# A change to a kernel

A Trainium2 kernel in raw Bass. Each change is traced through the code before it is run; then its result is given, and at the end why.

## The inputs

From the reference program:

~~~python
D_MODEL = 1024
BATCH = 1
SEQ = 256
DEPTH = 2
HGRN_HEADS = 4
HGRN_DIM = 128
HGRN_WIDTH = HGRN_HEADS * HGRN_DIM
RET_HEADS = 4
RET_DIM = 128
RET_WIDTH = RET_HEADS * RET_DIM
SWA_Q_HEADS = 8
SWA_KV_HEADS = 2
SWA_DIM = 64
SWA_Q_WIDTH = SWA_Q_HEADS * SWA_DIM
SWA_KV_WIDTH = SWA_KV_HEADS * SWA_DIM
WINDOW = 128
SWA_BLOCK = 128
N_BRANCHES = 3
CHUNK = 64
ROPE_THETA = 10000.0
N_MEM = 256
X_HEADS = 4
X_DIM = D_MODEL // X_HEADS
PEER_HEADS = 8
PEER_N_KEYS = 128
PEER_N_EXPERTS = PEER_N_KEYS * PEER_N_KEYS
PEER_TOPK = 16
PEER_QDIM = 256
PEER_HALF = PEER_QDIM // 2
PEER_TOK_BLOCK = 128
EPS = 1e-6
NEG_BIG = -1e30
TINY = 1e-30
IN_SIZES = (HGRN_WIDTH,) * 4 + (RET_WIDTH,) * 4 + (SWA_Q_WIDTH, SWA_KV_WIDTH, SWA_KV_WIDTH, N_BRANCHES * D_MODEL)
IN_COLS = int(sum(IN_SIZES))
IN_SPLITS = tuple(int(c) for c in np.cumsum(IN_SIZES)[:-1])
kernel_name = 'hybrid_hgrn2_retnet_swa_peer'
_drawn_inputs = setup_inputs
def setup_inputs(seed: int = 0) -> dict:
    key = jax.random.key(seed)
    ks = jax.random.split(key, 24)
    f32 = jnp.float32
    nrm = lambda k, shape, scale: jax.random.normal(k, shape, f32) * scale
    gain = lambda k, shape: 1.0 + 0.02 * jax.random.normal(k, shape, f32)
    offset = jax.random.randint(ks[2], (BATCH, 1), 0, 4096, dtype=jnp.int32)
    positions = offset + jnp.arange(SEQ, dtype=jnp.int32)[None, :]
    return {
        'x': nrm(ks[0], (BATCH, SEQ, D_MODEL), 1.0),
        'mem': nrm(ks[1], (BATCH, N_MEM, D_MODEL), 1.0),
        'positions': positions,
        'ln_mix': gain(ks[3], (DEPTH, D_MODEL)),
        'w_in': nrm(ks[4], (DEPTH, D_MODEL, IN_COLS), D_MODEL ** -0.5),
        'lb_param': nrm(ks[5], (DEPTH, HGRN_WIDTH), 1.0),
        'hgrn_norm': gain(ks[6], (DEPTH, HGRN_WIDTH)),
        'swa_sinks': nrm(ks[7], (DEPTH, SWA_Q_HEADS), 0.5),
        'w_br_hgrn': nrm(ks[8], (DEPTH, HGRN_WIDTH, D_MODEL), HGRN_WIDTH ** -0.5),
        'w_br_ret': nrm(ks[9], (DEPTH, RET_WIDTH, D_MODEL), RET_WIDTH ** -0.5),
        'w_br_swa': nrm(ks[10], (DEPTH, SWA_Q_WIDTH, D_MODEL), SWA_Q_WIDTH ** -0.5),
        'w_out': nrm(ks[11], (DEPTH, D_MODEL, D_MODEL), D_MODEL ** -0.5),
        'ln_xq': gain(ks[12], (DEPTH, D_MODEL)),
        'ln_xkv': gain(ks[13], (DEPTH, D_MODEL)),
        'w_xq': nrm(ks[14], (DEPTH, D_MODEL, D_MODEL), D_MODEL ** -0.5),
        'w_xk': nrm(ks[15], (DEPTH, D_MODEL, D_MODEL), D_MODEL ** -0.5),
        'w_xv': nrm(ks[16], (DEPTH, D_MODEL, D_MODEL), D_MODEL ** -0.5),
        'w_xo': nrm(ks[17], (DEPTH, D_MODEL, D_MODEL), D_MODEL ** -0.5),
        'ln_ffn': gain(ks[18], (DEPTH, D_MODEL)),
        'peer_wq': nrm(ks[19], (DEPTH, D_MODEL, PEER_HEADS * PEER_QDIM), D_MODEL ** -0.5),
        'peer_keys': nrm(ks[20], (DEPTH, 2, PEER_HEADS, PEER_N_KEYS, PEER_HALF), PEER_HALF ** -0.5),
        'peer_u': nrm(ks[21], (DEPTH, PEER_N_EXPERTS, D_MODEL), D_MODEL ** -0.5),
        'peer_v': nrm(ks[22], (DEPTH, PEER_N_EXPERTS, D_MODEL), PEER_HEADS ** -0.5),
        'ln_final': gain(ks[23], (D_MODEL,)),
    }
def setup_inputs(seed=0):
    import zlib
    import numpy as np
    out = dict(_drawn_inputs(seed))
    spreads = {}
    factors = {'swa_sinks': 4.165, 'ln_xq': 3.651, 'ln_xkv': 3.042, 'ln_final': 2.904}
    for name, (base, spread) in spreads.items():
        noise = np.random.default_rng([zlib.crc32(name.encode()), seed]).standard_normal(out[name].shape)
        drawn = base * np.exp(spread * noise) if base else spread * noise
        out[name] = jnp.asarray(drawn.astype(out[name].dtype))
    for name, factor in factors.items():
        out[name] = (out[name] * factor).astype(out[name].dtype)
    return out
~~~

## The kernel

This version passes the check below. Parts that the changes do not touch are left out, as marked.

~~~python
from contextlib import ExitStack
import numpy as np
import concourse.bass as bass
from concourse import mybir
ALU = mybir.AluOpType
ACT = mybir.ActivationFunctionType
AX = mybir.AxisListType
F32 = mybir.dt.float32
F32R = mybir.dt.float32r
BF16 = mybir.dt.bfloat16
I32 = mybir.dt.int32
U32 = mybir.dt.uint32
P = 128
D = 1024
KC = D // P
T = 256
NT = T // P
DEPTH = 2
EPS = 1e-6
TINY = 1e-30
NEG_BIG = -1e30
HEADS = 4
SWA_DIM = 64
N_MEM = 256
XH = 4
PH = 8
TOPK = 16
NK = 128
SLOTS = 4
AHEAD = 96
BATCH = 4
CHUNK = 16
CHUNKS = T // CHUNK
BATCHES = T // BATCH
GB = 8
# ... lines 36 to 42 stand in the diff
G_BR0, G_LATE, G_BR1, G_BR2 = 15, 16, 17, 18
G_BR = (G_BR0, G_BR1, G_BR2)
G_OUT, G_XK, G_XQ, G_XV, G_XO = 19, 21, 23, 25, 27
G_WQ = 29
G_AHEAD = 33
G_MAIN = G_AHEAD + AHEAD // SLOTS
N_MAIN = (NK - AHEAD) // 2
G_TAIL = G_MAIN + N_MAIN
N_TAIL = AHEAD // SLOTS
GROUPS = G_TAIL + N_TAIL
T_RQ, T_RV, T_RG, T_SQ, T_SKV, T_HF, T_HQ, T_HI, T_HG, T_GATE = 0, 8, 12, 16, 20, 24, 28, 32, 36, 40
T_LATE = 64
T_BR = (60, 68, 72)
T_OUT, T_XK, T_XQ, T_XV, T_XO, T_WQ, TILES = 76, 84, 92, 100, 108, 116, 132
P_RV, P_SV, P_HI, P_XV, PAIRS = 0, 2, 3, 5, 9
SQUARES = KC + KC + KC // 2
GATES_OF = (0, KC, 2 * KC)
LEVELS = (0, 1, 2, 4, 8, 16, 32, 64, 128)
CHAIN = 146
def lay_constants():
    f = np.float32
    lin = np.arange(64, dtype=f) * (f(1) / f(63))
    lin[-1] = 1
    ret = (10000.0 ** (-lin.astype(np.float64))).astype(f)
    swa = (10000.0 ** (-np.arange(0, SWA_DIM, 2) / SWA_DIM)).astype(f)
# ... lines 68 to 95 left out
def build(nc, a):
    ctx = ExitStack()
    with ctx:
        def sb(name, shape, dt=F32):
            return ctx.enter_context(nc.sbuf_tensor(name, shape, dt))
        sems = {}
        def sem(name):
            if name not in sems:
                sems[name] = ctx.enter_context(nc.semaphore(name))
            return sems[name]
# ... lines 106 to 108 left out
        w_lo = sb("w_lo", [P, SLOTS, D], F32R)
        h_r = sb("h_r", [P, 2, KC, T], F32R)
        with nc.sbuf_tensor("o_r", [P, 6144], F32R) as o_r:
            pass
        o_f = sb("o_f", [P, 6144])
        freq = sb("freq", [P, 2])
        ident = sb("ident", [P, P])
        iota = sb("iota", [P, P], BF16)
        iota_f = sb("iota_f", [P, P])
        ones = sb("ones", [P, P])
        zeros = sb("zeros", [P, P], BF16)
        smalls = sb("smalls", [P, DEPTH, 44])
        small = sb("small", [P, 44])
        gains = {"mix": 0, "xq": 8, "xkv": 16, "ffn": 24}
        hgain = small[:, 32:36]
        sink = small[:, 36:44]
        lower_all = sb("lower_all", [P, DEPTH, HEADS])
        low = sb("low", [P, HEADS])
        oml = sb("oml", [P, HEADS])
        gfin = sb("gfin", [P, KC])
        eps_pair = sb("eps", [P, 2])
        eps, spare = eps_pair[:, 0:1], eps_pair[:, 1:2]
        rinv = sb("rinv", [P, T])
        minv = sb("minv", [P, N_MEM])
        negm = sb("negm", [P, 8])
# ... lines 134 to 139 stand in the diff
            v = of[:, at:at + n]
            if of is arena and dt is not F32:
                v = v.bitcast(dt)
            if len(shape) == 1:
                return v
            names = "abcd"[:len(shape)]
            return v.rearrange(f"p ({' '.join(names)}) -> p {' '.join(names)}",
                               **{k: n for k, n in zip(names, shape)})
        rq = part(0, HEADS, T)
        rk = part(1024, HEADS, T)
        rtmp = part(2048, HEADS, T)
        st = part(3072, HEADS, 3 * P)
        rv = part(4608, NT, 512)
        rg = part(5632, HEADS, T)
        rgs = part(6656, HEADS, T)
        hf = part(7680, HEADS, T)
        hq = part(8704, HEADS, T)
        hi = part(9728, NT, 512)
        hg = part(10752, HEADS, T)
        wqk = part(11776, 5, T)
        wtmp = part(13056, 5, T)
        wv = part(14336, NT, P)
        gates = part(14592, 24, T)
        decay = part(20736, HEADS, 3 * P)
        level_mask = part(22272, 7, P, dt=I32)
# ... lines 165 to 182 left out
        span = part(2048, 4 * T)
        small_f = part(8704, 4 * T)
        hgo = part(2048, HEADS, T)
        square = part(14592, KC, T)
        h = part(16640, KC, T)
        xq = part(0, KC, T)
        xp = part(2048, 8, N_MEM)
        xpt = part(4096, XH, 2, T)
        mem = part(24832, KC, N_MEM)
        kT = part(11776, KC, N_MEM)
        xv = part(18688, NT, D)
        keys = part(20736, 2 * PH, NK)
        actv = part(0, AHEAD, T)
        kscore = part(10240, 2, NT, SLOTS, NK)
        pq = part(14336, 2 * SLOTS, T)
        cand = part(16640, PH, TOPK * TOPK)
        candw = part(18688, PH, TOPK * TOPK)
        hot = part(20736, P, TOPK, dt=BF16)
        cidx = part(21760, PH, TOPK, dt=U32)
        cij = part(21888, 2, P, dt=U32)
        cijb = part(22144, 2, P, dt=BF16)
        cbest = part(22272, NT, PH, TOPK)
        gsum = part(22528, NT, PH)
        work = part(22784, NT, SLOTS, NK)
        best = part(23808, NT, PH, 2, TOPK)
# ... lines 208 to 216 stand in the diff
        product = part(24576, T)
        lbp = part(P, DEPTH, HEADS)
        branch_r = [part(0, 3, HEADS, T, of=o_r), part(3072, 3, HEADS, T, of=o_r)]
        mn_r = [part(0, KC, N_MEM, of=o_r), part(2048, KC, N_MEM, of=o_r)]
        xo_r = mn_r
        hr = [h_r[:, 0], h_r[:, 1]]
# ... lines 223 to 228 stand in the diff
            return bank[:, b:b + banks, :].rearrange("p b n -> p (b n)").rearrange(pattern, **k)
        def tile_out(n):
            return bank[:, 4 + n % 2, 0:T]
        def batches_of(q):
            n = BATCHES // MIXED
            return range(min(n, q * n // (WOVEN - 2)), min(n, (q + 1) * n // (WOVEN - 2)))
        def bc(ap, axis, n):
            s = list(ap.shape)
            s.insert(axis, n)
            return ap.unsqueeze(axis).to_broadcast(s)
        def loaded(eng, g, s):
            eng.wait_ge(sem(f"slot{s}_loaded"), (g + 1) * 16)
        def used(eng, g, s):
            eng.wait_ge(sem(f"slot{s}_used"), g + 2)
        block = ctx.enter_context(nc.Block())
        @block.sync
        def _(sp):
            sp.dma_start(lbp, a["lb"]).then_inc(sem("lb_loaded"), 16)
            for k in range(0, KC, 2):
                sp.dma_start(x[:, k:k + 2, :], a["x"][:, k:k + 2, :]).then_inc(sem(f"x{k}_loaded"), 16)
            for dst, src in ((smalls[:, :, :], a["small"]), (freq[:, :], a["c_freq"]), (ident[:, :], a["c_ident"]),
                             (iota_f[:, :], a["c_iota"]), (gfin[:, :], a["gfin"])):
                sp.dma_start(dst, src).then_inc(sem("consts"), 16)
            def load(g, s):
                sp.dma_start(ring[:, s, :], a["stream"][bass.ds(g * SLOTS + s, 1)].rearrange("a p n -> (a p) n")
# ... lines 254 to 259 left out
            with sp.Fori(0, DEPTH) as l:
                def gate_tile(j, parity):
                    sp.wait_ge(sem("multiplied"), l * NK + j * GB - GB)
                    sp.dma_start(gate_tiles[:, parity], a["gates"][:, :, bass.ds(j * GB, GB), :].rearrange("c p b t -> p c b t")
                                 ).then_inc(sem(f"gate{parity}_loaded"), 16)
# ... lines 265 to 267 left out
                with sp.Fori(1, G_MAIN + 1) as g:
                    refills(g)
                for parity in range(2):
                    sp.wait_ge(sem(f"gates_kept{parity}"), l * 128 + 144)
                sp.dma_start(gate_tiles[:, 0], a["gates"][:, :, 0:GB, :].rearrange("c p b t -> p c b t")
                             ).then_inc(sem("gate0_loaded"), 16)
                refills(G_MAIN + 1)
                sp.dma_start(gate_tiles[:, 1], a["gates"][:, :, GB:2 * GB, :].rearrange("c p b t -> p c b t")
                             ).then_inc(sem("gate1_loaded"), 16)
                with sp.Fori(0, N_MAIN // 8 - 1) as i:
                    for r in range(2):
                        for k in range(4):
                            refills(G_MAIN + 2 + 4 * r + k + i * 8)
# ... lines 281 to 286 left out
                with sp.Fori(0, N_TAIL // 4 - 1) as i:
                    for r in range(2):
                        refills(G_TAIL + 1 + r * 2 + i * 4, (0, 1))
                        gate_tile(N_MAIN // 4 + 1 + r + i * 2, 1 - r)
                        refills(G_TAIL + 1 + r * 2 + i * 4, (2, 3))
                        refills(G_TAIL + 2 + r * 2 + i * 4)
                refills(GROUPS - 3, (0, 1))
                gate_tile(NK // GB - 1, 1)
                refills(GROUPS - 3, (2, 3))
                refills(GROUPS - 2)
                refills(GROUPS - 1)
                refills(GROUPS)
            for k in range(0, KC, 2):
                sp.wait_ge(sem("final"), k + 2)
                sp.dma_start(a["out"][:, k:k + 2, :], h[:, k:k + 2, :]).then_inc(sem("stored"), 16)
            for s in range(1, SLOTS):
                sp.wait_ge(sem(f"slot{s}_loaded"), (DEPTH * GROUPS + 1) * 16)
            sp.wait_ge(sem("stored"), KC // 2 * 16)
        N_CONST = 5 * 16
        @block.gpsimd
        def _(pool):
            def low_part(g, s):
                pool.wait_ge(sem(f"high{s}"), g + 1)
                pool.tensor_tensor(w_lo[:, s, :], ring[:, s, :], w_hi[:, s, :], ALU.subtract
                                   ).then_inc(sem(f"low{s}"), 1)
            low_part(0, 0)
# ... lines 313 to 319 stand in the diff
        @block.tensor
        def _(pe):
            pe.wait_ge(sem("setup_dve"), 1)
            pe.sem_inc(sem("spread"), 2)
            for s in range(SLOTS):
                pe.sem_inc(sem(f"slot{s}_used"), 1)
            def rms_sums(src, chunks, ready, at, out):
                pe.wait_ge(ready, at)
                for k in range(chunks):
                    m = pe.matmul(out, ones[:, :], src[:, k, :], start=(k == 0), stop=(k == chunks - 1))
                return m
            def rms_pairs(at, b=6):
                for k in range(KC):
                    if k % 2 == 0:
                        pe.wait_ge(sem("squared"), at + k // 2 + 1)
                    m = pe.matmul(bank[:, b, 0:T], ones[:, :], square[:, k, :], start=(k == 0), stop=(k == KC - 1))
                m.then_inc(sem("summed"), 1)
            rms_pairs(0)
            pe.wait_ge(sem("consts"), N_CONST)
            with pe.Fori(0, DEPTH) as l:
                def ev(name, n=1, per=1):
                    pe.wait_ge(sem(name), l * per + n)
                def settle():
                    pe.sem_inc(sem("pe_settled"), 1)
                def wait_tile(g, s):
# ... lines 345 to 381 left out
                def groups(g0, count, n0, tile, src):
                    settle()
                    with pe.Fori(0, count) as i:
                        group(g0 + i, n0 + i * SLOTS, tile, src)
                settle()
                with pe.Fori(0, 2) as i:
# ... lines 388 to 515 left out
                with pe.Fori(0, 2) as i:
# ... lines 517 to 537 left out
                with pe.Fori(0, 2) as i:
# ... lines 539 to 556 left out
                def square_sum(k):
                    pe.wait_ge(sem("squared"), l * SQUARES + KC // 2 + KC + k + 1)
                    return pe.matmul(bank[:, 6, 0:T], ones[:, :],
                                     square[:, k, :] if isinstance(k, int) else
                                     square[:, bass.ds(k, 1), :].rearrange("p a t -> p (a t)"),
                                     start=False, stop=True, skip_group_check=True)
                pe.matmul(bank[:, 6, 0:T], zeros[:, :], bc(zeros[:, :], 1, 2), start=True, stop=True)
                with pe.Fori(0, 2) as i:
# ... lines 565 to 570 left out
                def key_scores(i, r):
                    pe.wait_ge(sem("bank_free"), l * TILES + T_WQ + (i * 2 + r + 1) * SLOTS + 2)
                    pe.wait_ge(sem("keys_out"), l * 4 + i * 2 + r + 1)
                    for t in range(NT):
                        for k in range(SLOTS):
                            m = pe.matmul(bank[:, 2 * r + t, k * P:(k + 1) * P],
                                          pq[:, r * SLOTS + k, t * P:(t + 1) * P],
                                          keys[:, bass.ds((i * 2 + r) * SLOTS + k, 1), :].rearrange("p a n -> p (a n)"),
# ... lines 579 to 582 left out
                with pe.Fori(0, 2) as i:
# ... lines 584 to 587 left out
                            if (r, k) == (1, 1):
                                key_scores(i, 0)
                    key_scores(i, 1)
                def up(g, s, b, parity):
                    wait_tile(g, s)
                    pe.wait_ge(sem("up_free"), l * NK + b + 1)
                    for k in range(KC):
                        m = product3(tile_out(parity), weights(s, k), [v[:, k, :] for v in hr], k == 0, k == KC - 1)
                    m.then_inc(sem(f"slot{s}_used"), 1)
                def up_group(i):
                    for s in range(SLOTS):
                        up(G_AHEAD + i, s, i * SLOTS + s, s)
                settle()
                with pe.Fori(0, PURE) as i:
                    up_group(i)
                def selection_turn(t):
                    ev("selected", t + 1, NT)
                    for n in range(3):
                        m = pe.transpose(bank[:, t, n * P:(n + 1) * P], sel[:, t, n, :], ident[:, :])
                    m.then_inc(sem("sel_turned"), 1)
                ev("keys_out", 6, 4)
                for t in range(NT):
                    selection_turn(t)
                    up(G_AHEAD + PURE, t, PURE * SLOTS + t, t)
                def spread(j, parity):
# ... lines 613 to 620 stand in the diff
                    for q in range(WOVEN):
                        for j in batches_of(q):
                            spread(i * (BATCHES // MIXED) + j, j % 2)
                        up(G_AHEAD + PURE + (q + 2) // SLOTS + i * (WOVEN // SLOTS), (q + 2) % SLOTS,
                           ALONE + q + i * WOVEN, q)
                ev("sel_turned_out", 2, 2)
                for b in range(4):
                    pe.matmul(bank[:, b, :], zeros[:, :], bc(zeros[:, :], 1, 4), start=True, stop=True)
                for q in range(ALONE + MIXED * WOVEN, AHEAD):
                    up(G_AHEAD + q // SLOTS, q % SLOTS, q, q)
                def down(g, s, n, parity):
                    wait_tile(g, s)
                    pe.wait_ge(sem("gated"), l * NK + n + 1)
                    for t in range(NT):
                        for u, v in ((0, 0), (1, 0), (0, 1)):
                            for half in range(2):
                                m = pe.matmul(bank[:, 2 * t + half, :], gated_r[v][:, parity, t * P:(t + 1) * P],
                                              (w_hi, w_lo)[u][:, s, half * 512:(half + 1) * 512],
                                              start=False, stop=True, skip_group_check=True)
                        m.then_inc(sem(f"slot{s}_used") if t else sem("down_half"), 1)
                settle()
                with pe.Fori(0, N_MAIN) as i:
                    for r in range(2):
                        up(G_MAIN + i, 2 * r, AHEAD + i * 2 + r, r)
                        down(G_MAIN + i, 2 * r + 1, i * 2 + r, r)
                settle()
                with pe.Fori(0, N_TAIL) as i:
# ... lines 648 to 660 left out
        def _(act):
            def high_part(g, s):
                loaded(act, g, s)
                act.activation(w_hi[:, s, :], ring[:, s, :], ACT.Copy).then_inc(sem(f"high{s}"), 1)
# ... lines 665 to 675 left out
            for parity in range(2):
                act.sem_inc(sem(f"gates_kept{parity}"), 16)
# ... lines 678 to 683 left out
            with act.Fori(0, DEPTH) as l:
# ... lines 685 to 691 left out
                def parts(src, dst, made, at, per, done):
                    ev(made, at, per)
                    act.activation(dst, src, ACT.Copy).then_inc(sem(done), 1)
# ... lines 695 to 706 left out
                def evac(g, s, dst):
                    used(act, l * GROUPS + g, s)
                    act.activation(dst, tile_out(s).rearrange("p (a t) -> p a t", a=dst.shape[1]), ACT.Copy
# ... lines 710 to 714 left out
                def evac_groups(g0, count, out):
                    with act.Fori(0, count) as i:
# ... lines 717 to 720 left out
                def by_feature(dst):
                    return lambda n: dst[:, bass.ds(n, 1), :]
                def evac_pair(g, s, pair, dst, cols=2 * P):
                    ev("token_half", pair + 1, PAIRS)
                    act.activation(dst(0), tile_out(0)[:, 0:cols], ACT.Copy).then_inc(sem("bank_free"), 1)
                    used(act, l * GROUPS + g, s)
                    act.activation(dst(1), tile_out(1)[:, 0:cols], ACT.Copy).then_inc(sem("bank_free"), 1)
# ... lines 728 to 730 left out
                def evac_tokens(g, pair, dst, n0=0):
                    for s in (0, 2):
                        evac_pair(g, s, pair + s // 2,
                                  lambda t: dst[:, t, bass.ds((n0 + s) * P, 2 * P)])
# ... lines 735 to 765 left out
                def window_turned(half):
                    ev("win_turned", half + 1, 2)
                    act.activation(wpt, bank[:, 0:4, 0:3 * P], ACT.Copy).then_inc(sem("win_turned_out"), 1)
                def window_out(half):
                    ev("win_summed", half + 1, 2)
                    p0 = half * SWA_DIM
                    act.activation(branch_r[0][p0:p0 + SWA_DIM, 1, :, :],
                                   pview(6, 2, "p (h t) -> p h t", h=4)[p0:p0 + SWA_DIM], ACT.Copy
# ... lines 774 to 818 left out
                def scores_across():
                    ev("level_scored", 9, 9)
                    act.activation(st[:, :, P:2 * P], bank[:, 2, :].rearrange("p (h t) -> p h t", h=HEADS), ACT.Copy
# ... lines 822 to 870 left out
                act.dma_start(keys, a["keys"][bass.ds(l, 1)].rearrange("a p g n -> (a p) g n")
# ... lines 872 to 880 left out
                with act.Fori(0, 2) as i:
                    evac_tokens(G_XV + i, P_XV + i * 2, xv, i * SLOTS)
                for hd in range(XH):
                    ev("x_turned", hd + 1, XH)
                    act.activation(xpt[:, hd], bank[:, hd, :].rearrange("p (c t) -> p c t", c=2), ACT.Copy
# ... lines 886 to 894 left out
                with act.Fori(0, 2) as i:
                    def scores_out(r):
                        act.wait_ge(sem("keys_scored"), l * 4 + i * 2 + r + 1)
                        act.wait_ge(sem("keys_read"), l * 4 + i * 2 + r + 1)
                        act.activation(kscore[:, r], bank[:, 2 * r:2 * r + 2, :].rearrange("p t (k n) -> p t k n", k=SLOTS),
                                       ACT.Copy).then_inc(sem("keys_out"), 1)
                    evac_group(G_WQ + i * 2, by_feature(pq))
                    for k in range(SLOTS):
                        evac(G_WQ + i * 2 + 1, k, by_feature(pq)(SLOTS + k))
                        if k == 1:
                            scores_out(0)
                    scores_out(1)
                def gelu(g, s, parity, slot):
                    used(act, l * GROUPS + g, s)
                    act.activation(actv[:, slot, :] if isinstance(slot, int) else
                                   actv[:, bass.ds(slot, 1), :].rearrange("p a t -> p (a t)"),
                                   tile_out(parity), ACT.Gelu).then_inc(sem("up_free"), 1)
                    high_part(l * GROUPS + g + 1, s)
                def gelu_group(i):
                    for s in range(SLOTS):
                        gelu(G_AHEAD + i, s, s, i * SLOTS + s)
                with act.Fori(0, PURE - 1) as i:
                    gelu_group(i)
                ev("cand_max", NT, NT)
                act.activation(cbest, cbest, ACT.Exp).then_inc(sem("cand_exp"), 1)
# ... lines 920 to 928 stand in the diff
                    act.wait_ge(sem("spread"), l * BATCHES + j + 3)
                    act.activation(chunk[:, :, at:at + BATCH],
                                   bank[:, 6 + parity, :].rearrange("p (t b) -> p b t", t=BATCH), ACT.Copy
                                   ).then_inc(sem("spread_free"), 1)
                per_chunk = CHUNK // BATCH
                with act.Fori(0, MIXED) as i:
                    for q in range(WOVEN):
                        for j in batches_of(q):
                            kept = sem(f"gates_kept{j // per_chunk % 2}")
                            chunk = stage[:, j // per_chunk % 2]
                            if j % per_chunk == 0:
                                act.wait_ge(kept, l * 128 + i * 64 + j // per_chunk // 2 * 16 + 16)
                            spread_out(i * (BATCHES // MIXED) + j, j % 2, chunk, j % per_chunk * BATCH)
                            if j % per_chunk == per_chunk - 1:
                                act.wait_ge(sem("spread_free"), l * BATCHES + i * (BATCHES // MIXED) + j + 3)
                                act.dma_start(a["gates"][bass.ds(i * (CHUNKS // MIXED) + j // per_chunk, 1)].rearrange(
                                    "c p b t -> (c p) b t"), chunk).then_inc(kept, 16)
                        gelu(G_AHEAD + PURE + (q + 2) // SLOTS + i * (WOVEN // SLOTS), (q + 2) % SLOTS, q,
                             ALONE + q + i * WOVEN)
                for q in range(ALONE + MIXED * WOVEN, AHEAD):
                    gelu(G_AHEAD + q // SLOTS, q % SLOTS, q, q)
                def gated_high(m, parity):
                    act.wait_ge(sem("multiplied"), l * NK + m + 1)
                    act.activation(gated_r[0][:, parity, :], product, ACT.Copy
                                   ).then_inc(sem("gated_high"), 1)
                gated_high(0, 0)
                with act.Fori(0, N_MAIN) as i:
                    for r in range(2):
                        gated_high(i * 2 + r + 1, 1 - r)
                        gelu(G_MAIN + i, 2 * r, r, TURN + i * 2 + r)
                        split_next(G_MAIN + i, 2 * r + 1)
# ... lines 960 to 965 left out
                with act.Fori(0, N_TAIL - 1) as i:
# ... lines 967 to 969 left out
                def y_out(t, half):
                    act.activation(y_rows[:, t, half * 512:(half + 1) * 512], bank[:, 2 * t + half, :], ACT.Copy
# ... lines 972 to 985 left out
        def _(dve):
            chained = [0]
            def link(ins):
                chained[0] += 1
                ins.then_inc(sem("setup_chain"), 1)
# ... lines 991 to 999 left out
            for d in range(DEPTH):
                link(dve.tensor_tensor(lower_all[:, d, :], lbp[:, d, :], top, ALU.subtract))
# ... lines 1002 to 1007 left out
            for d in range(DEPTH):
                link(dve.tensor_tensor(lbp[:, d, :], lbp[:, d, :], top, ALU.mult))
# ... lines 1010 to 1012 left out
            for d in range(DEPTH):
                link(dve.tensor_tensor(lower_all[:, d, :], lower_all[:, d, :], lbp[:, 0, :], ALU.subtract))
            dve.wait_ge(sem("consts"), N_CONST)
            link(dve.tensor_copy(iota[:, :], iota_f[:, :]))
            def scaled(n, gain, done, then=None):
# ... lines 1018 to 1020 left out
                for k in range(KC):
                    dve.scalar_tensor_tensor(h[:, k, :], x[:, k, :], gain[:, k:k + 1], rinv[:, :],
                                             ALU.mult, ALU.mult).then_inc(sem(done), 1)
# ... lines 1024 to 1027 left out
            with dve.Fori(0, DEPTH) as l:
                chained = [0]
                def link(ins):
                    chained[0] += 1
                    ins.then_inc(sem("chain"), 1)
# ... lines 1033 to 1039 left out
                def low_of(dst, src, hi, high, at, per, done):
                    ev(high, at, per)
                    dve.tensor_tensor(dst, src, hi, ALU.subtract).then_inc(sem(done), 1)
# ... lines 1043 to 1046 left out
                link(dve.tensor_copy(small[:, :], smalls[:, bass.ds(l, 1), :].rearrange("p a n -> p (a n)")))
                link(dve.tensor_copy(low[:, :], lower_all[:, bass.ds(l, 1), :].rearrange("p a n -> p (a n)")))
                link(dve.tensor_scalar(oml[:, :], low[:, :], -1.0, 1.0, ALU.mult, ALU.add))
# ... lines 1050 to 1059 left out
                for n in range(2):
                    link(dve.tensor_scalar(ang, posf, freq[:, n:n + 1], None, ALU.mult))
                    for dst, quarter in ((sinb, 0.0), (cosb, 0.25)):
                        link(dve.tensor_scalar(turn, ang, 1 / two_pi, quarter, ALU.mult, ALU.add))
                        link(dve.tensor_scalar(turn, turn, magic, None, ALU.add))
                        link(dve.tensor_scalar(turn, turn, magic, None, ALU.subtract))
                        link(dve.scalar_tensor_tensor(red, turn, -c1, ang, ALU.mult, ALU.add))
                        link(dve.scalar_tensor_tensor(red, turn, -c2, red, ALU.mult, ALU.add))
                        link(dve.scalar_tensor_tensor(red, turn, -c3, red, ALU.mult, ALU.add))
# ... lines 1069 to 1071 left out
                def rope(dst, rotated, tmp, n, tiles):
                    link(dve.tensor_tensor(tmp, rotated, bc(sinb[:, n, :], 1, tiles), ALU.mult))
                    link(dve.tensor_tensor(dst, dst, bc(cosb[:, n, :], 1, tiles), ALU.mult))
# ... lines 1075 to 1082 left out
                link(dve.tensor_tensor(rgs, rgs, rg, ALU.mult))
# ... lines 1084 to 1086 left out
                dve.tensor_tensor(st, bank[:, 0:4, 0:3 * P], decay, ALU.mult).then_inc(sem("ret_decayed"), 1)
# ... lines 1088 to 1092 left out
                link(dve.tensor_tensor(rrms, rrms, pview(6, 2, "p (h t) -> p h t", h=HEADS), ALU.mult))
                dve.tensor_tensor(rrms, rrms, rgs, ALU.mult).then_inc(sem("ret_out"), 1)
# ... lines 1095 to 1101 left out
                def window_softmax(half, between=None):
                    ev("win_scored", half + 1, 2)
                    link(dve.scalar_tensor_tensor(wp, bank[:, 0:4, 0:3 * P], SWA_DIM ** -0.5, bc(window, 1, 4),
                                                  ALU.mult, ALU.add))
                    link(dve.tensor_reduce(mx2[:, :, 0], wp[:, :, 0:P], AX.X, ALU.max))
                    link(dve.tensor_reduce(mx2[:, :, 1], wp[:, :, P:3 * P], AX.X, ALU.max))
                    sk = bc(sink[:, half * 4:half * 4 + 4], 2, 2)
                    link(dve.tensor_tensor(mx2, mx2, sk, ALU.max))
                    link(dve.tensor_tensor(esink[:, :].rearrange("p (j t) -> p j t", t=2), sk, mx2, ALU.subtract))
                    dve.tensor_scalar(negm[:, :], mx[:, :], -1.0, None, ALU.mult).then_inc(sem("win_max"), 1)
# ... lines 1112 to 1117 left out
                    link(dve.tensor_tensor(wp[:, :, 0:P], wp[:, :, 0:P], bc(rs2[:, :, 0], 2, P), ALU.mult))
                    dve.tensor_tensor(wp[:, :, P:3 * P], wp[:, :, P:3 * P], bc(rs2[:, :, 1], 2, 2 * P), ALU.mult
# ... lines 1120 to 1124 left out
                for hd in range(HEADS):
                    dve.tensor_scalar(c3d[:, hd, :], c3d[:, hd, :], oml[:, hd:hd + 1], low[:, hd:hd + 1],
                                      ALU.mult, ALU.add)
                    link(dve.tensor_scalar(k3d[:, hd, :], k3d[:, hd, :], oml[:, hd:hd + 1], None, ALU.mult))
                link(dve.tensor_scalar(cum, cum, TINY, None, ALU.max))
                link(dve.scalar_tensor_tensor(qin, hq.rearrange("p h t -> p (h t)"), P ** -0.5, qin, ALU.mult, ALU.mult))
                link(dve.tensor_scalar(small_f, cum, 2.0 ** -40, 2.0 ** 60, ALU.is_lt, ALU.mult))
                dve.scalar_tensor_tensor(cum, small_f, 1.0, cum, ALU.max, ALU.mult).then_inc(sem("forget"), 1)
                dve.sem_inc(sem("level_ready"), 1)
                def log_sums():
                    ev("log_forget")
                    link(dve.scalar_tensor_tensor(cum, small_f, float(-60 * np.log(2.0) / 2.0 ** 60), cum,
                                                  ALU.mult, ALU.add))
# ... lines 1138 to 1141 left out
                def span_of(m):
                    c = halves(cum, m)
                    dve.tensor_tensor(halves(span, m)[:, :, 0, :], bc(c[:, :, 0, m - 1], 2, m), c[:, :, 0, :],
                                      ALU.subtract).then_inc(sem("span_ready"), 1)
                def take_level(i):
                    ev("level_scored", i + 1, 9)
                    if i == 0:
                        return dve.tensor_tensor(st2, scored, bc(bc(ident[:, :], 1, 2), 1, HEADS), ALU.mult)
                    settle()
                    return dve.copy_predicated(st2, bc(bc(level_mask[:, i - 1, :], 1, 2), 1, HEADS), scored)
# ... lines 1152 to 1160 left out
                for i, m in enumerate(LEVELS):
# ... lines 1162 to 1166 left out
                    dve.tensor_tensor(halves(left, m)[:, :, 0, :], halves(kin, m)[:, :, 0, :],
                                      halves(span, m)[:, :, 0, :], ALU.mult)
                    link(dve.tensor_tensor(halves(right, m)[:, :, 1, :], halves(qin, m)[:, :, 1, :],
                                           halves(span, m)[:, :, 1, :], ALU.mult))
                    dve.sem_inc(sem("level_ready"), 1)
                    if i < 8:
                        c = halves(cum, m)
                        link(dve.tensor_tensor(c[:, :, 1, :], c[:, :, 1, :], bc(c[:, :, 0, m - 1], 2, m), ALU.add))
# ... lines 1175 to 1179 left out
                def gate_branch(b, tiles=range(SLOTS)):
                    g0 = GATES_OF[b]
                    ev("gates_ready", b + 1, 3)
                    for s in tiles:
# ... lines 1184 to 1187 left out
                        if b == 0:
                            dve.tensor_tensor(o, y, g, ALU.mult).then_inc(sem("bank_free"), 1)
                        else:
                            dve.tensor_tensor(g, y, g, ALU.mult).then_inc(sem("bank_free"), 1)
# ... lines 1192 to 1199 left out
                link(dve.tensor_tensor(hgs, hgs, hg, ALU.mult))
                for hd in range(HEADS):
                    ins = dve.tensor_scalar(hgs[:, hd, :], hgs[:, hd, :], hgain[:, hd:hd + 1], None, ALU.mult)
                link(ins)
                ev("hgrn_squared")
                summed = pview(6, 2, "p (h t) -> p h t", h=HEADS)
                link(dve.tensor_tensor(summed, summed, hgs, ALU.mult))
                for k in range(KC):
                    dve.scalar_tensor_tensor(mem[:, k, :], mem[:, k, :], gain["xkv"][:, k:k + 1], minv[:, :],
                                             ALU.mult, ALU.mult).then_inc(sem("mn_made"), 1)
                ev("hgrn_rooted")
                link(dve.reciprocal(rinv[:, :], rinv[:, :]))
                dve.tensor_tensor(hgo, summed, bc(rinv[:, :], 1, HEADS), ALU.mult).then_inc(sem("hgrn_out"), 1)
# ... lines 1213 to 1225 left out
                def add_tiles(g0, n0):
                    with dve.Fori(0, 2) as i:
                        for s in range(SLOTS):
                            used(dve, l * GROUPS + g0 + i, s)
                            o = x[:, bass.ds(i * SLOTS + s, 1), :].rearrange("p a t -> p (a t)")
# ... lines 1231 to 1235 left out
                dve.tensor_scalar(negm[:, :], mx[:, :], -(2 * P) ** -0.5, None, ALU.mult).then_inc(sem("x_max"), 1)
                ev("x_exp", 8, 8)
                link(dve.reciprocal(rsum[:, :], rsum[:, :]))
                dve.tensor_tensor(xp, xp, bc(rsum[:, :], 2, N_MEM), ALU.mult).then_inc(sem("x_probs"), 1)
# ... lines 1240 to 1264 left out
                for q in range(4):
                    ev("keys_out", q + 3, 4)
                    top16([(best[:, t, 2 * q + k // 2, k % 2, :], idx[:, t, 2 * q + k // 2, k % 2, :],
                            kscore[:, q % 2, t, k, :], work[:, t, k, :]) for t in range(NT) for k in range(SLOTS)],
                          "keys_read")
                for t in range(NT):
                    link(dve.tensor_copy(idxb[:, t], idx[:, t]))
                    link(dve.tensor_tensor(cand.rearrange("p h (i j) -> p h i j", i=TOPK),
                                           bc(best[:, t, :, 0, :], 3, TOPK), bc(best[:, t, :, 1, :], 2, TOPK), ALU.add))
                    top16([(cbest[:, t, hd], cidx[:, hd], cand[:, hd], candw[:, hd]) for hd in range(PH)])
                    link(dve.tensor_copy(gsum[:, t], cbest[:, t, :, 0]))
                    dve.tensor_tensor(cbest[:, t], cbest[:, t], bc(gsum[:, t], 2, TOPK), ALU.subtract
                                      ).then_inc(sem("cand_max"), 1)
                    cflat = cidx.rearrange("p h k -> p (h k)")
                    dve.tensor_single_scalar(cij[:, 0, :], cflat, 4, ALU.logical_shift_right)
                    link(dve.tensor_single_scalar(cij[:, 1, :], cflat, 15, ALU.bitwise_and))
                    link(dve.tensor_copy(cijb, cij))
                    for side in range(2):
                        link(dve.tensor_tensor(hot, bc(cijb[:, side, :], 2, TOPK), bc(iota[:, 0:TOPK], 1, P), ALU.is_equal))
                        hot4 = hot.rearrange("p (h k) i -> p h k i", h=PH)
                        link(dve.tensor_tensor(hot4, hot4, bc(idxb[:, t, :, side, :], 2, TOPK), ALU.mult))
                        link(dve.tensor_reduce(sel[:, t, side, :], hot, AX.X, ALU.add))
                        if t == NT - 1:
                            if side == 0:
                                ev("cand_exp")
                                link(dve.tensor_reduce(gsum, cbest, AX.X, ALU.add))
# ... lines 1291 to 1304 stand in the diff
                    dve.tensor_tensor(w_lo[:, s, :], ring[:, s, :], w_hi[:, s, :], ALU.subtract
                                      ).then_inc(sem(f"low{s}"), 1)
# ... lines 1307 to 1316 stand in the diff
                    if not (isinstance(m, int) and m == 0):
                        dve.wait_ge(sem("gated"), l * NK + m)
                    dve.tensor_tensor(product.rearrange("p (c t) -> p c t", c=CHUNKS),
                                      a3.rearrange("p (c t) -> p c t", c=CHUNKS), gate_tiles[:, parity, :, b, :], ALU.mult
                                      ).then_inc(sem("multiplied"), 1)
                def gated_low(m, parity):
                    dve.wait_ge(sem("gated_high"), l * NK + m + 1)
# ... lines 1324 to 1332 stand in the diff
                ev("gate0_loaded", 16, 128)
                multiply(0, TURN, 0, 0)
                gated_low(0, 0)
                def main(i, last):
                    for r in range(16):
                        n, g = i * 16 + r, G_MAIN + i * 8 + r // 2
                        used(dve, l * GROUPS + g - 1 + r % 2, 3 - 2 * (r % 2))
                        if r % 8 == 7:
                            dve.wait_ge(sem(f"gate{1 - r // 8}_loaded"), l * 128 + i * 16 + 16 * (1 + r // 8))
                        multiply(n + 1, 0 if last and r == 15 else TURN + n + 1, (r + 1) // 8 % 2, (r + 1) % 8)
                        low_part(g + r % 2, 2 - 2 * (r % 2))
                        gated_low(n + 1, (r + 1) % 2)
                        low_part(g + r % 2, 3 - 2 * (r % 2))
                with dve.Fori(0, N_MAIN // 8 - 1) as i:
                    main(i, False)
                main(N_MAIN // 8 - 1, True)
                settle()
                low_part(G_TAIL, 2)
                def tail(i, last):
                    for r in range(16):
                        s, g = r % 4, G_TAIL + i * 4 + r // 4
                        n = NK - AHEAD + i * 16 + r
                        if not (last and r == 15):
                            used(dve, l * GROUPS + g - (s == 0), (s - 1) % 4)
                            dve.wait_ge(sem("up_free"), l * NK + n + 4)
# ... lines 1358 to 1361 left out
                        if s == 0:
                            low_part(g, 3)
                        elif not (last and r > 12):
                            low_part(g + 1, s - 1)
                with dve.Fori(0, N_TAIL // 4 - 1) as i:
# ... lines 1367 to 1379 left out
def kernel(x, mem, positions, ln_mix, w_in, lb_param, hgrn_norm, swa_sinks, w_br_hgrn, w_br_ret, w_br_swa, w_out,
# ... lines 1381 to 1393 left out
    for l in range(DEPTH):
# ... lines 1395 to 1401 left out
        for g, part in ((G_RQ, rq), (G_RK, rk), (G_RV, rv), (G_RG, rg), (G_SQ, sq[:, pair]), (G_HF, hf), (G_HQ, hq),
                        (G_HI, hi), (G_HG, hg), (G_GATE, gl[:, :late]), (G_LATE, gl[:, late:]), (G_XK, w_xk[l]), (G_XV, w_xv[l]), (G_OUT, w_out[l]),
                        (G_XQ, w_xq[l]), (G_XO, w_xo[l]), (G_WQ, peer_wq[l])):
            put(g, tiles(np.asarray(part)))
        for s, part in enumerate((sv, sv, sk, sk)):
            put(G_SKV, tiles(part), s)
        for b, part in enumerate((w_br_ret[l], np.asarray(w_br_swa[l])[pair], w_br_hgrn[l])):
# ... lines 1409 to 1413 left out
        put(G_AHEAD, np.roll(u[:AHEAD], TURN, axis=0))
        m = out[G_MAIN * SLOTS:G_TAIL * SLOTS].reshape(N_MAIN, SLOTS, P, D)
# ... lines 1416 to 1442 left out
~~~

## The check

Each version is built for the chip and then run in the instruction-level simulator with its race detector on. The run must end, and the outputs must be finite and agree with the reference within bounds. A version can fail by a data race, a semaphore race, a deadlock, NaN or inf, wrong values, a read of memory that it has not written, or a refusal by the build. The simulator fills memory that was never written with NaN and refuses most reads of bytes that still belong to an earlier tile. The race detector takes semaphore waits and drains, with what follows from them, as order. Queue order serves between TensorE's matmuls and transposes, except in the row-tile case below; on another engine it does not order a compute instruction's write after an earlier compute instruction's read, whatever the distance. It also counts as data races, when nothing orders them, two engines on one PSUM bank and 32-partition quadrant, reads included; two matmuls from different row tiles of one tiling mode into one bank and quadrant; and two Pool instructions in which different Q7 cores both read or both write the same 16 partitions, the cores being counted from each operand's start partition. A wait on an engine's compute instruction covers its earlier compute instructions. Most reads of SBUF or PSUM bytes last written under another tensor's name are refused, padding included.

## Change 1, to the kernel above

~~~diff
--- before.py
+++ after.py
@@ -36,7 +36,7 @@
 PURE = 9
 MIXED = 2
 ALONE = PURE * SLOTS + 2
-WOVEN = 20
+WOVEN = 24
 TURN = 2 * AHEAD - NK
 G_RQ, G_RK, G_RV, G_RG, G_SQ, G_SKV, G_HF, G_HQ, G_HI, G_HG = range(10)
 G_GATE = 10
@@ -134,6 +134,8 @@
         mx = sb("mx", [P, 8])
         rsum = sb("rsum", [P, 8])
         esink = sb("esink", [P, 8])
+        with nc.sbuf_tensor("arena_r", [P, 27392], F32R) as arena_r:
+            pass
         arena = sb("arena", [P, 27392])
         def part(at, *shape, dt=F32, of=arena):
             n = int(np.prod(shape)) // (2 if dt is BF16 else 1)
@@ -208,9 +210,10 @@
         idx = part(24320, NT, PH, 2, TOPK, dt=U32)
         idxb = part(24832, NT, PH, 2, TOPK, dt=BF16)
         sel = part(22784, NT, 3, P)
-        selT = part(26624, 3, T)
-        one1 = part(24576, 2, BATCH, P)
-        one2 = part(25600, 2, BATCH, P)
+        col2 = part(26624, T)
+        w_head_r = part(26880, T, of=arena_r)
+        one1 = part(5120, 2, BATCH, P, of=o_r)
+        one2 = part(24576, 2, BATCH, 2, P, of=arena_r)
         stage = part(1024, 2, NK, CHUNK, of=o_f)
         gate_tiles = part(1024, 2, CHUNKS, GB, CHUNK, of=o_f)
         y_rows = part(0, NT, D)
@@ -223,6 +226,7 @@
         gated_r = [part(0, 2, T, of=o_r), part(512, 2, T, of=o_r)]
         bank = ctx.enter_context(nc.psum_tensor("banks", [P, 8, 512], F32))
         four = bank[:, 0:4, :]
+        w_pair = bank[:, 2, :].rearrange("p (u t) -> p u t", u=2)
         mixed_2 = part(1024, 2, T)
         mixed = [mixed_2 if s == 2 else bank[:, s, :].rearrange("p (c t) -> p c t", c=2) for s in range(SLOTS)]
         def pview(b, banks, pattern, **k):
@@ -313,7 +317,7 @@
             with pool.Fori(0, DEPTH) as l:
                 for s in range(1, SLOTS):
                     low_part(l * GROUPS, s)
-                with pool.Fori(1, G_AHEAD + PURE + 1) as g:
+                with pool.Fori(1, G_MAIN) as g:
                     for s in range(SLOTS):
                         low_part(l * GROUPS + g, s)
                 low_part(l * GROUPS + GROUPS, 0)
@@ -613,8 +617,9 @@
                     pe.wait_ge(sem("hot_ready"), l * BATCHES + j + 1)
                     pe.wait_ge(sem("spread_free"), l * BATCHES + j + 1)
                     for t in range(BATCH):
-                        m = pe.matmul(bank[:, 6 + parity, t * P:(t + 1) * P], one1[:, parity, t, :], one2[:, parity, t, :],
-                                      start=True, stop=True)
+                        for u in range(2):
+                            m = pe.matmul(bank[:, 6 + parity, t * P:(t + 1) * P], one1[:, parity, t, :],
+                                          one2[:, parity, t, u, :], start=(u == 0), stop=(u == 1))
                     m.then_inc(sem("spread"), 1)
                 settle()
                 with pe.Fori(0, MIXED) as i:
@@ -920,9 +925,9 @@
                 gelu_group(PURE - 1)
                 for t in range(NT):
                     ev("sel_turned", t + 1, 2)
-                    act.activation(selT[:, :, t * P:(t + 1) * P],
-                                   bank[:, t, 0:3 * P].rearrange("p (a t) -> p a t", a=3),
-                                   ACT.Copy).then_inc(sem("sel_turned_out"), 1)
+                    act.activation(w_head_r[:, t * P:(t + 1) * P], bank[:, t, 2 * P:3 * P], ACT.Copy)
+                    act.activation(col2[:, t * P:(t + 1) * P], bank[:, t, P:2 * P], ACT.Copy
+                                   ).then_inc(sem("sel_turned_out"), 1)
                     gelu(G_AHEAD + PURE, t, t, PURE * SLOTS + t)
                 ev("keys_read", 6, 4)
                 def spread_out(j, parity, chunk, at):
@@ -1291,14 +1296,15 @@
                                 link(dve.reciprocal(gsum, gsum))
                             dve.tensor_tensor(sel[:, side, 2, :].rearrange("p (h k) -> p h k", h=PH), cbest[:, side],
                                               bc(gsum[:, side], 2, TOPK), ALU.mult).then_inc(sem("selected"), 1)
-                def one_hots(j, parity):
-                    dve.wait_ge(sem("spread"), l * BATCHES + j + 1)
+                def one_hots(i, j, parity):
+                    dve.wait_ge(sem("spread"), l * BATCHES + i * (BATCHES // MIXED) + j + 1)
                     dve.tensor_tensor(one1[:, parity], bc(iota_f[:, :], 1, BATCH),
-                                      bc(selT[:, 0, bass.ds(j * BATCH, BATCH)], 2, P), ALU.is_equal)
+                                      bc(bank[:, bass.ds(i, 1), j * BATCH:(j + 1) * BATCH].rearrange("p a t -> p (a t)"), 2, P),
+                                      ALU.is_equal)
                     for t in range(BATCH):
-                        at = bass.ds(j * BATCH + t, 1)
-                        ins = dve.tensor_scalar(one2[:, parity, t, :], iota_f[:, :], selT[:, 1, at], selT[:, 2, at],
-                                                ALU.is_equal, ALU.mult)
+                        at = bass.ds(i * P + j * BATCH + t, 1)
+                        ins = dve.scalar_tensor_tensor(one2[:, parity, t], bc(iota_f[:, :], 1, 2), col2[:, at],
+                                                       w_pair[:, :, at].to_broadcast([P, 2, P]), ALU.is_equal, ALU.mult)
                     ins.then_inc(sem("hot_ready"), 1)
                 def low_part(g, s):
                     dve.wait_ge(sem(f"high{s}"), l * GROUPS + g + 1)
@@ -1307,10 +1313,14 @@
                 settle()
                 with dve.Fori(0, MIXED) as i:
                     dve.wait_ge(sem("sel_turned_out"), l * NT + i + 1)
+                    at = bass.ds(i * P, P)
+                    dve.tensor_tensor(w_pair[:, 1, at], bank[:, bass.ds(i, 1), 2 * P:3 * P].rearrange("p a t -> p (a t)"),
+                                      w_head_r[:, at], ALU.subtract)
+                    dve.tensor_copy(w_pair[:, 0, at], w_head_r[:, at]).then_inc(sem("weights_split"), 1)
+                    dve.wait_ge(sem("weights_split"), l * MIXED + i + 1)
                     for q in range(WOVEN):
                         for j in batches_of(q):
-                            one_hots(i * (BATCHES // MIXED) + j, j % 2)
-                        low_part(G_AHEAD + PURE + 1 + q // SLOTS + i * (WOVEN // SLOTS), q % SLOTS)
+                            one_hots(i, j, j % 2)
                 def multiply(m, slot, parity, b):
                     a3 = actv[:, slot, :] if isinstance(slot, int) else \
                         actv[:, bass.ds(slot, 1), :].rearrange("p a t -> p (a t)")
@@ -1324,9 +1334,6 @@
                     dve.tensor_tensor(gated_r[1][:, parity, :], product, gated_r[0][:, parity, :],
                                       ALU.subtract).then_inc(sem("gated"), 1)
                 settle()
-                for g in range(G_AHEAD + PURE + 1 + MIXED * WOVEN // SLOTS, G_MAIN):
-                    for s in range(SLOTS):
-                        low_part(g, s)
                 low_part(G_MAIN, 0)
                 low_part(G_MAIN, 1)
                 dve.wait_ge(sem("up_free"), l * NK + AHEAD + 2)
~~~

### Trace

1. The hunks in order.
- `WOVEN` goes from 20 to 24, which affects `batches_of` and the PE, Act and DVE `MIXED` loops.
- `arena_r` (F32R, 27392 words) is opened and closed just before `arena`.
- `selT` goes. `col2` (arena 26624..26880) and `w_head_r` (arena_r 26880..27136) appear. `one1` moves to o_r 5120..6144. `one2` becomes [2, 4, 2, 128] in arena_r at 24576..26624.
- `w_pair` is a view of PSUM bank 2.
- Pool's `low_part` loop now ends at `G_MAIN`.
- `spread` issues two matmuls per token.
- Act copies only the weight and column parts of bank t.
- `one_hots` reads banks 0/1 and `w_pair`. The semaphore `weights_split` is new.
- DVE drops its `low_part` calls below `G_MAIN`.

2. `WOVEN = 24`. `ALONE` = 9·4+2 = 38 and `MIXED * WOVEN` = 48, so the straight tail starts at q = 86, below 96. For i=1, q=23: group offset 9 + 25//4 + 6 = 21, slot 25%4 = 1, tile number 38+23+24 = 85, and 21·4+1 = 85. The next is q=86, group 21, slot 2, so nothing is skipped. `batches_of`: n=32, divisor 22; q=0 gives 0..0, q=11 gives 16..16, q=21 gives 30..31, q=22 and 23 give none. All 32 batches are met. PE and Act use the same ranges, and bank parity q equals the parity of the tile number because 38 and 24 are even.

3. `arena_r`. The name is opened and released immediately before `arena`, the way `o_r` precedes `o_f`, so the two share bytes and space does not grow. In `part`, `if of is arena and dt is not F32` is false for `of=arena_r`, so the view stays F32R.

4. Overlap by address. `one1` occupies 1024 words, 5120..6144, exactly the end of `o_r`. `stage` and `gate_tiles` are 1024..5120 and `gated_r` is 0..1024, so all are disjoint from it. `branch_r[1]` (3072..6144) covers `one1`, under the same name. DVE writes `one1` after `sel_turned_out`, which follows Act's `sel_turned` wait, which follows PE's earlier matmuls; the branch reads are finished. `one2` has 2048 words, 24576..26624, the same range the old `one1` plus `one2` filled.

5. Are any bytes read under the wrong name? `one1` is written and read as o_r, while `one2` and `w_head_r` are written and read as arena_r. `col2` stays in arena. After the mix, `product` (arena 24576..24832) is fully written by `multiply` before it is read. In layer 1, `mem`, `idx` and `idxb` share these bytes, but the old one-hots and `selT` destroyed their contents too, so they had to be written afresh each layer; those writes are under `arena`. The printed lines show `idx` passed to `top16` and `idxb` written from it before `idxb` is read. The `mem` load is left out.

6. DVE writing `one2` over `idx` and `idxb`: could its own earlier reads still be open? The `hot4` multiply that reads `idxb` is linked on `chain`, and `settle()` stands before the `MIXED` loop. Its body is left out, but the later sel products feed `selected`, on which PE waits before `selection_turn`; that returns through Act as `sel_turned_out`. The link on `chain` covers the reads in any case.

7. Pool `low_part`. G_MAIN = 33+24 = 57, so Pool does groups 1..56 and DVE starts at 57. The removed DVE calls were groups 43..56: the set is complete with no doubles. Can increments of `low{s}` mix? DVE's `low_part(G_MAIN, 0)` waits `high0` for group 57, which Act makes in `gelu` of group 56 after `used`; PE used that slot only after its low part was ready. Pool's increment for 56 therefore precedes DVE's for 57. The operands `ring`, `w_hi` and `w_lo` are SBUF, legal for Pool. Pool takes slots in the order Act makes them, so no cycle forms. The waits removed with DVE's calls were on `high{s}` for tiles that DVE no longer touches.

8. Act's copies. `w_head_r` carries no increment, but the following `col2` does, and a wait on that covers the earlier instruction. DVE at i=0 waits `l*NT+1` and reads bank 0, while PE and Act may be on bank 1: different banks. At i=1 it waits for 2, when Act has finished bank 1.

9. `w_pair` setup. `tensor_tensor` takes bank i (PSUM) and `w_head_r` (SBUF): one PSUM tensor input, the limit the Trainium skill's PSUM page gives, and an fp32 output to bank 2. Then `tensor_copy` fills half 0 and increments `weights_split`. The wait on `l*MIXED+i+1` reads 1, 2 in layer 0 and 3, 4 in layer 1, and covers both writes before the read. i=1 writes columns 128..255 and 384..511, disjoint from those read at i=0.

10. Who else touches bank 2? `key_scores` wrote banks 2 and 3 and Act's `scores_out` read them, both before `sel_turned_out`. During the mix PE writes 4 to 7, and Act reads 4 to 7. The later danger is `for b in range(4): pe.matmul(bank[:, b, :], zeros...` now that DVE reads banks 0 to 2 so late: does that matmul follow DVE? PE's last `spread` waits `hot_ready` at `l*64+64`, which DVE raises on the last instruction of the last `one_hots`; earlier DVE reads are covered. The old `ev("sel_turned_out", 2, 2)` alone would not suffice, but the `hot_ready` wait precedes it on PE.

11. `one_hots` shapes. `one1`: iota [P,4,P] against bank [P,4] broadcast to [P,4,P], columns j·4..j·4+3 of bank i, row side 0. `one2`: iota [P,2,P], scalar `col2[:, at]`, in1 `w_pair[:, :, at]` [P,2,1] broadcast to [P,2,P]; only in1 is PSUM. `at` = i·128+j·4+t: first 0, middle 128, last 128+124+3 = 255. These match the old `selT` planes 0, 1, 2.

12. Reuse of parity. `spread` starts at 2. Batch b waits ≥ b+1, so batches up to b−2 are done: b=0 passes at once, b=2 needs one spread, b=63 needs 64, meaning batches 0..61. The expression adds `i * 32`, as the call did before. In layer 1, `l*64` carries on.

13. `spread` arithmetic. For each t, u=0 starts and u=1 accumulates on the same columns; the next t's start clears bits over the bank but leaves data, and no earlier t is accumulated again. The sum is head plus the rounded remainder, times an exact 0/1, so precision is kept. Both operands are F32R and are written as F32R by DVE.

14. `product` over `one2`: `dve.wait_ge(sem("up_free"), l * NK + AHEAD + 2)` comes after Act has read the last ups, which PE issued after its spreads. In layer 1, DVE's rewrite of bank 2 follows a long chain through PE and Act.

15. No fault was found. The riskiest new access is DVE's long reading of banks 0 to 2 while PE later zeroes them; `pe.wait_ge(sem("hot_ready"), l * BATCHES + j + 1)` closes it. The remaining doubt lies in the left-out arena names and the shared-byte name check. The forecast is a pass.

Verdict before the run: it passes the check (chance of passing: 84 in 100).

### Result

The version passed the check. It also gave the right result on a Trainium2 chip.

## Why change 1 passed

A near version read memory that it had not written, or went out of bounds:

~~~text
RuntimeError: Attempt to read data for sbuf tensor arena (id: 33) accessed memory that's potentially conflicting with
  - arena_r (line 137, 
~~~

From that version to this one:

~~~diff
--- before.py
+++ after.py
@@ -212,5 +212,4 @@
         sel = part(22784, NT, 3, P)
         col2 = part(26624, T)
-        w_head = part(26880, T)
         w_head_r = part(26880, T, of=arena_r)
         one1 = part(5120, 2, BATCH, P, of=o_r)
@@ -1317,6 +1316,6 @@
                     at = bass.ds(i * P, P)
                     dve.tensor_tensor(w_pair[:, 1, at], bank[:, bass.ds(i, 1), 2 * P:3 * P].rearrange("p a t -> p (a t)"),
-                                      w_head[:, at], ALU.subtract)
-                    dve.tensor_copy(w_pair[:, 0, at], w_head[:, at]).then_inc(sem("weights_split"), 1)
+                                      w_head_r[:, at], ALU.subtract)
+                    dve.tensor_copy(w_pair[:, 0, at], w_head_r[:, at]).then_inc(sem("weights_split"), 1)
                     dve.wait_ge(sem("weights_split"), l * MIXED + i + 1)
                     for q in range(WOVEN):
~~~

The easiest place to break was the weight head. Act writes it rounded through `w_head_r = part(26880, T, of=arena_r)`, and `arena_r` shares its bytes with `arena`. DVE then needs the same values twice, for the remainder and for the copy into `w_pair`.

Here both readers use the writer's name: `w_head_r[:, at], ALU.subtract)` and `dve.tensor_copy(w_pair[:, 0, at], w_head_r[:, at])`. The wait on `sel_turned_out`, raised by Act's following `col2` copy, puts the reads after the write.

The near version differs only in `w_head = part(26880, T)`, a view of `arena` at the same offset, and in those two reads. Its run stopped with a read of `arena` "potentially conflicting with - arena_r". The message does not name the view; the pair is likely Act's write of `w_head_r` and DVE's first read of `w_head`, the subtract.

The deciding rule is the check's own: most reads of bytes last written under another tensor's name are refused. The message shows it applied. The address is the same either way; no chip run of the near version is shown.

`one1` and `one2` keep to one name each, `o_r` and `arena_r`. The `weights_split` wait orders `w_pair` before its readers, and the last `hot_ready` wait keeps PE's zeroing of banks 0 to 2 behind DVE's reads.

The trace in hindsight. Step 5 decided it: "`one2` and `w_head_r` are written and read as arena_r" is the point on which the near version stopped. Step 15 ranked the PSUM reads in banks 0 to 2 as riskier, yet named "the shared-byte name check" as a remaining doubt; the pass settles that doubt for the simulator.



Among the steps resting on left-out lines: 4 (the branch reads), 5 (the `mem` load and the body of `top16`), 6 (the body of `settle()`, though the link on `chain` serves without it), 7 (the body of `wait_tile`) and 14 (the starting count of `up_free` and the chain into layer 1).

To carry over. When a change lays a second tensor name of another dtype over an arena, list for each new view the name that last wrote its bytes and the name of each reader; most reads through the other name are refused by this check even at the same offset and properly ordered.
